# A change to a kernel

A Trainium2 kernel in Tile. Each change is traced through the code before it is run; then its result is given, and at the end why.

## The inputs

From the reference program:

~~~python
D_MODEL = 1024
BATCH = 1
SEQ = 512
DEPTH = 1
HEAD_DIM = 64
FOX_HEADS = 8
NSA_HEADS = 8
NSA_KV_GROUPS = 2
NSA_REP = NSA_HEADS // NSA_KV_GROUPS
CMP_BLOCK = 32
CMP_STRIDE = 16
CMP_HIDDEN = 256
SLC_BLOCK = 64
SLC_TOPK = 16
WINDOW = 512
Q_BLOCK = 128
REL_BUCKETS = 32
REL_MAX_DIST = 128
D_FF = 4 * D_MODEL
RMS_EPS = 1e-6
NEG_INF = -1e30
FORCED_SCORE = 1e4
SCALE = HEAD_DIM ** -0.5
FOX_W = FOX_HEADS * HEAD_DIM
NSA_W = NSA_HEADS * HEAD_DIM
KV_W = NSA_KV_GROUPS * HEAD_DIM
IN_SPLITS = (FOX_W, FOX_W, FOX_W, FOX_HEADS,
             NSA_W, KV_W, KV_W, KV_W, KV_W, KV_W, KV_W, 3 * NSA_HEADS,
             D_MODEL, D_MODEL)
IN_WIDTH = sum(IN_SPLITS)
GRID_W = 64
CTX_LEN = 256
N_HEADS = 8
N_KV_HEADS = 2
HEAD_DIM_2 = 128
ROPE_THETA = 10000.0
CONV_DIM = 512
CONV_WIDTH = 31
FFN_DIM = 2816
FFN_CONV_WIDTH = 3
EPS = 1e-6
Q_DIM = N_HEADS * HEAD_DIM_2
KV_DIM = N_KV_HEADS * HEAD_DIM_2
IN_DIM = Q_DIM + 2 * KV_DIM + 2 * CONV_DIM + 2 * D_MODEL
def setup_inputs(seed=0):
    out = dict(first_inputs(seed))
    for name, value in second_inputs(seed + 1).items():
        if name != "x":
            out[name + "_2"] = value
    return out
def setup_inputs(seed=0):
    import zlib
    import numpy as np
    out = dict(_drawn_inputs(seed))
    spreads = {}
    factors = {'g_attn': 3.253,
     'cmp_pe_k': 6.225,
     'ctx_2': 8.0,
     'c_ctx_2': 3.549,
     'b_mod_2': 2.823,
     'norm1_g_2': 8.0,
     'q_norm_g_2': 8.0,
     'k_norm_g_2': 8.0,
     'conv_dw_b_2': 22.118,
     'conv_ln_g_2': 34.257,
     'conv_ln_b_2': 33.24,
     'norm2_g_2': 8.0,
     'ffn_dw_b_2': 23.131,
     'final_g_2': 9.161}
    for name, (base, spread) in spreads.items():
        noise = np.random.default_rng([zlib.crc32(name.encode()), seed]).standard_normal(out[name].shape)
        drawn = base * np.exp(spread * noise) if base else spread * noise
        out[name] = __import__('jax').numpy.asarray(drawn.astype(out[name].dtype))
    for name, factor in factors.items():
        out[name] = (out[name] * factor).astype(out[name].dtype)
    return out
~~~

## The kernel

This version passes the check below. Parts that the changes do not touch are left out, as marked.

~~~python
from collections import deque
from contextlib import ExitStack, nullcontext
import numpy as np
import concourse.bass as bass
import concourse.tile as tile
from concourse import mybir
F32 = mybir.dt.float32
F32R = mybir.dt.float32r
AF = mybir.ActivationFunctionType
OP = mybir.AluOpType
AX = mybir.AxisListType
PSUM = bass.MemoryType.PSUM
T = 512
D = 1024
NEG = -1e30
P_W = 4
P_TA = 38
P_PT = 2
P_CV0 = 0
P_CV1 = 1.5
P_AHEAD = 80
P_RF = 2.4
P_RN = 0.85
P_RC = 0.8
P_RG = 1.6
P_L1 = 2
P_L2 = 1
P_WU = 11
P_ORD = "q1 k1 g0 g1 q2 k2 g2 g3 q3 k3 g4 g5 ks nq0 kw g6 nq1 g7 g8 nq2 g9 g10 nq3 g11 g12 g13 g14 g15"
P_S2 = 3
EPS = 1e-6
_V = {}
_n = 0
for _name, _w in (("g_attn", 8), ("g_mlp", 8), ("g_final", 8), ("n1", 8), ("n2", 8), ("fin", 8),
                  ("b_mod", 48), ("qg", 1), ("kg", 1), ("dw", 124), ("dwb", 4), ("lng", 4), ("lnb", 4),
                  ("fw", 66), ("fb", 22), ("c", 8), ("cctx", 8), ("pek", 32), ("pev", 32)):
    _V[_name] = (_n, _w)
    _n += _w
NV = _n
class Side:
    def __init__(self):
        self.todo, self.got, self.debt = [], {}, 0.0
    def add(self, name, gen):
        self.todo.append((name, gen))
    def one(self):
        if not self.todo:
            return False
        name, gen = self.todo[0]
        try:
            next(gen)
        except StopIteration as e:
            self.got[name] = e.value
            self.todo.pop(0)
        return True
    def step(self, n):
        self.debt += n
        while self.debt >= 1:
            self.debt -= 1
            if not self.one():
                self.debt = 0.0
    def need(self, name):
        while name not in self.got:
            assert self.one(), name
        return self.got[name]
    def drain(self):
        while self.one():
            pass
def run(gen):
    try:
        while True:
            next(gen)
    except StopIteration as e:
        return e.value
def emit(tc, A, out, dbg=None):
    nc = tc.nc
    dve, act, pe, pool, sp = nc.vector, nc.scalar, nc.tensor, nc.gpsimd, nc.sync
    top = ExitStack()
    cst = top.enter_context(tc.tile_pool(name="cst", bufs=1))
    pw = top.enter_context(tc.tile_pool(name="pw", bufs=P_W))
    px = top.enter_context(tc.tile_pool(name="px", bufs=8))
    sm = top.enter_context(tc.tile_pool(name="sm", bufs=8))
    dr = top.enter_context(tc.tile_pool(name="dr", bufs=1, space=bass.MemoryType.DRAM))
    pacc = top.enter_context(tc.tile_pool(name="pacc", bufs=3, space=PSUM))
    psc = top.enter_context(tc.tile_pool(name="psc", bufs=2, space=PSUM))
    ptp = top.enter_context(tc.tile_pool(name="ptp", bufs=2, space=PSUM))
    pov = top.enter_context(tc.tile_pool(name="pov", bufs=1, space=PSUM))
    def f(ap):
        return ap.bitcast(F32)
    def D_(name, ap):
        if dbg is not None and name in dbg:
            sp.dma_start(dbg[name], ap)
    def table(name, after):
        with tc.issue_after(after.ins):
            act.preload_act_table_set(name)
    vec = cst.tile([128, NV], F32, name="vec")
    ga = cst.tile([128, 8], F32, name="ga")
    sp.dma_start(ga, A["vec"][:, :8])
    ident = cst.tile([128, 128], F32, name="ident")
    ones = cst.tile([128, 128], F32, name="ones")
    dve.memset(ones, 1.0)
    epsT = cst.tile([128, 1], F32, name="epsT")
    dve.memset(epsT, EPS)
    def V(name, i=0, n=1):
        o = _V[name][0]
        return vec[:, o + i:o + i + n]
    def wload(src, kt, n, ahead=True):
        with tc.high_priority(offset=P_AHEAD) if ahead else nullcontext():
            st = pw.tile([128, 1024], F32, tag="st", name="st", bufs=3)
            sp.dma_start(st[:, :kt * n], src)
            wh = pw.tile([128, 1024], F32R, tag="wh", name="wh")
            wl = pw.tile([128, 1024], F32R, tag="wl", name="wl")
            act.copy(wh[:, :kt * n], st[:, :kt * n])
            dve.tensor_sub(wl[:, :kt * n], st[:, :kt * n], f(wh[:, :kt * n]))
        r = "p (k n) -> p k n"
        return (wh[:, :kt * n].rearrange(r, n=n), wl[:, :kt * n].rearrange(r, n=n))
    def mm3(o, l, r, start, stop):
        pe.matmul(o, l[0], r[0], start=start, stop=False)
        pe.matmul(o, l[0], r[1], start=False, stop=False)
        pe.matmul(o, l[1], r[0], start=False, stop=stop)
    def gemm_steps(o, w, rhs, start=True, stop=True):
        n = len(rhs)
        for k in range(n):
            mm3(o, (w[0][:, k, :], w[1][:, k, :]), rhs[k], start and k == 0, stop and k == n - 1)
            if k % 2 and k < n - 1:
                yield
    def gemm_t(*a, **k):
        run(gemm_steps(*a, **k))
    def split(pool_, src, scale=None, tags=("t", "t"), name="s"):
        hi = pool_.tile([128, T], F32R, tag=tags[0], name=name + "h")
        lo = pool_.tile([128, T], F32R, tag=tags[1], name=name + "l")
        if scale is None:
            act.copy(hi, src)
            dve.tensor_sub(lo, src, f(hi))
        else:
            act.activation(hi, src, AF.Copy, scale=scale)
            dve.scalar_tensor_tensor(lo, src, scale, f(hi), op0=OP.mult, op1=OP.subtract)
        return hi, lo
    def scaled_split(src, g):
        hi, lo = hl()
        last[0] = act.activation(hi, src, AF.Copy, scale=g)
        dve.scalar_tensor_tensor(lo, src, g, f(hi), op0=OP.mult, op1=OP.subtract)
        return hi, lo
    last = [None]
    def shifted_split(src, g, r, b):
        t = tt("hx")
        dve.scalar_tensor_tensor(t, src, g, r, op0=OP.mult, op1=OP.mult)
        hi, lo = hl()
        act.activation(hi, t, AF.Identity, bias=b)
        dve.scalar_tensor_tensor(lo, t, b, f(hi), op0=OP.add, op1=OP.subtract)
        return hi, lo
    def hl(name="h"):
        return (px.tile([128, T], F32R, tag="hh", name=name + "h"),
                px.tile([128, T], F32R, tag="hl", name=name + "l"))
    def xt(name="x"):
        return px.tile([128, T], F32, tag="xr", name=name)
    def rstd_from(ps, dst, n=D):
        act.activation(dst, ps, AF.Ln, bias=epsT, scale=1.0 / n)
        return act.activation(dst, dst, AF.Exp, scale=-0.5)
    def newton(r, v):
        dve.tensor_mul(v, v, r)
        dve.tensor_mul(v, v, r)
        dve.tensor_scalar(v, v, -0.5, 1.5, op0=OP.mult, op1=OP.add)
        dve.tensor_mul(r, r, v)
    def colsum(tiles):
        ps = tp_t("cs")
        n = tiles[0].shape[1]
        for i, t in enumerate(tiles):
            pe.matmul(ps[:, :n], ones, t, start=i == 0, stop=i == len(tiles) - 1)
        return ps[:, :n]
    ph = ExitStack()
    pt = ph.enter_context(tc.tile_pool(name="ptA", bufs=P_TA))
    pb = ph.enter_context(tc.tile_pool(name="pbA", bufs=1))
    def tt(name, dt=F32):
        return pt.tile([128, T], dt, tag="t", name=name)
    def acc_t(name="acc"):
        return pacc.tile([128, T], F32, tag="acc", name=name)
    def sc_t(name="sc"):
        return psc.tile([128, T], F32, tag="sc", name=name)
    def tp_t(name="tp"):
        return ptp.tile([128, T], F32, tag="tp", name=name)
    def ov_t(name="ov"):
        return pov.tile([128, T], F32, tag="ov", name=name)
# ... lines 183 to 188 left out
    def first(c):
        for k in (2 * c, 2 * c + 1):
            x = xt()
            sp.dma_start(x, A["xT"][k])
            xs.append(x)
            h.append(scaled_split(x, ga[:, k:k + 1]))
            if k == 2 * c:
                w = wload(A["wnb"][c], 2, 288, ahead=False)
        if c == 1:
            sp.dma_start(vec, A["vec"])
        return w
    NB = pb.tile([128, 4, 288], F32, name="NB")
    rcol = pb.tile([128, 4], F32, name="rcol")
    R = pb.tile([128, T], F32, name="R")
    def nat4(ws, kt, n):
        o = [acc_t(), acc_t(), sc_t("nat"), sc_t("nat")]
        k0 = 0
        for w in ws:
            w = w()
            for k in range(kt):
                for i in range(4):
                    l = tuple(a[:, 128 * i:128 * (i + 1)] for a in h[k0 + k])
                    mm3(o[i][:, :n], l, (w[0][:, k, :], w[1][:, k, :]), k0 + k == 0, k0 + k == 7)
            k0 += kt
        return o
    nbp = nat4([lambda c=c: first(c) for c in range(4)], 2, 288)
    sp.dma_start(ident, A["ident"])
    def proj(j):
        o = acc_t()
        yield from gemm_steps(o, wload(A["w_in"][j], 8, 128), h)
        return o
    def stack_q(j):
        o = yield from proj(j)
        yield
        q = tt("q32")
        dve.scalar_tensor_tensor(q, o, 0.125, R, op0=OP.mult, op1=OP.mult)
        a, b = tt("QSa", F32R), tt("QSb", F32R)
        act.copy(a[0:64, :], q[0:64, :])
        dve.tensor_sub(a[64:128, :], q[0:64, :], f(a[0:64, :]))
        act.copy(b[64:128, :], q[64:128, :])
        dve.tensor_sub(b[0:64, :], q[64:128, :], f(b[64:128, :]))
        return a, b
    def stack_k(j):
# ... lines 232 to 236 left out
        for s in range(2):
            i, u = slice(64 * s, 64 * s + 64), slice(64 - 64 * s, 128 - 64 * s)
            kh, kl = tt("KH", F32R), tt("KL", F32R)
            act.copy(kh[i, :], k[i, :])
# ... lines 241 to 245 left out
    def gate(j, where):
        o = yield from proj(16 + j)
        yield
        za = where("gate")
        dve.tensor_mul(za, o, R)
        act.activation(za, za, AF.Tanh, scale=0.5)
        return za
    ev = [0]
    def evac(o, i):
        ev[0] += 1
        if ev[0] % 2:
            act.copy(o, i)
        else:
            dve.tensor_copy(o, i)
    def attend(QS, K, bias, gate_):
        PT = pb.tile([128, 13, 128], F32, tag="PT", name="PT", bufs=P_PT)
        def turn(i, n, S):
            tp = tp_t()
            for j in range(i + 1):
                pe.transpose(tp[:, 128 * j:128 * (j + 1)], S[:, 128 * j:128 * (j + 1)], ident)
            evac(PT[:, 3 * i:4 * i + 1, :], tp[:, :n].rearrange("p (j q) -> p j q", q=128))
        for i in range(4):
# ... lines 268 to 272 left out
            S = tt("S")[:, :n]
            nm = sm.tile([128, 1], F32, name="nm")
            dve.tensor_tensor_reduce(out=S, in0=sc[:, :n], in1=bias(i), scale=-1.0, scalar=3e38,
                                     op0=OP.add, op1=OP.min, accum_out=nm)
            su = sm.tile([128, 1], F32, name="su")
            act.activation(S, S, AF.Exp, bias=nm, scale=-1.0, accum_out=su)
            rc = sm.tile([128, 1], F32, name="rc")
            dve.reciprocal(rc, su)
            if gate_ is None:
                dve.tensor_scalar(S, S, rc, None, op0=OP.mult)
            else:
                dve.tensor_scalar(S, S, rc, gate_(i), op0=OP.mult, op1=OP.mult)
            late.append(lambda i=i, n=n, S=S: turn(i, n, S))
            yield
        return PT
    def pv(ov, s, v, PT, start, stop):
        for j in range(4):
            pe.matmul(ov[64 * s:64 * s + 64, 128 * j:], v(j), PT[:, 4 * j:10 + j:3, :] if j < 3 else PT[:, 12:13, :],
                      start=start and j == 0, stop=stop and j == 3)
    side = Side()
    late = deque()
    def catch_up(n):
        while len(late) > n:
            late.popleft()()
    def main(gen, rate):
        try:
            while True:
                next(gen)
                side.step(rate)
                cmp_.step(P_RC)
                catch_up(P_L1)
        except StopIteration as e:
            return e.value
    def compress():
        XM = []
        for s, (j, pname) in enumerate(((12, "pek"), (13, "pev"))):
# ... lines 309 to 315 left out
            for g in range(2):
                rows = slice(64 * g, 64 * g + 64)
                for par in range(2):
                    po = slice(64 * par, 64 * par + 64)
                    for half in range(2):
                        src = bass.AP(tensor=c32.tensor, offset=c32[rows, 16 * half + par:].offset,
# ... lines 322 to 326 left out
            XM.append(xm)
        hp = acc_t("hp")[:, :256]
        for c in range(8):
            st = pb.tile([128, 1024], F32, tag="w1", name="w1", bufs=2)
            sp.dma_start(st, A["w1"][c])
            w = st.rearrange("p (m s n) -> p m s n", s=2, n=256)
            for mm in range(2):
# ... lines 334 to 350 left out
        w2 = pb.tile([128, 2, 2, 64], F32, name="w2")
        sp.dma_start(w2, A["w2"])
        yield
        kp = acc_t()
        for b in range(2):
            for s in range(2):
                pe.matmul(kp[64 * s:64 * s + 64, 0:64], w2[:, 0, b, :], hT[:, b, 0:64], start=b == 0, stop=b == 1)
        KC = pb.tile([128, 2, 2, 32], F32R, name="KC")
# ... lines 359 to 361 left out
        VC = pb.tile([64, 2, 64], F32, name="VC")
        for g in range(2):
            vp = acc_t()
            for b in range(2):
                pe.matmul(vp[0:64, 0:64], hV[:, b, g].rearrange("p r c -> p (r c)"), w2[:, 1, b, :],
# ... lines 367 to 369 left out
    O = []
    def fox_bias(hd):
        ps = acc_t()
        pe.matmul(ps, ident[0:8, hd:hd + 1].to_broadcast([8, 128]), cT, start=True, stop=True)
        fa, fb, fc = tt("FBa"), tt("FBb"), tt("FBc")
        FB = [fa[:, 0:128], fb[:, 0:256], fa[:, 128:512], fc]
        for i in range(4):
            n = 128 * (i + 1)
            b = FB[i]
            act.activation(b, ps[:, :n], AF.Identity, bias=cn[:, i, hd:hd + 1], scale=-1.0)
            d = b[:, n - 128:]
            pool.affine_select(out=d, in_=d, pattern=[[-1, 128]], base=0, channel_multiplier=1,
                               compare_op=OP.is_ge, fill=NEG)
        return lambda i: FB[i]
    side.add("q0", stack_q(0))
    side.add("k0", stack_k(4))
    side.step(4)
    for i in range(4):
        act.copy(NB[:, i, :], nbp[i][:, :288])
    ssum = tt("ssum")
    with tc.issue_after(last[0].ins):
        act.activation(ssum, xs[0], AF.Square)
        for k in range(1, 8):
            q = tt("sq")
            act.activation(q, xs[k], AF.Square)
            dve.tensor_add(ssum, ssum, q)
    rstd_from(colsum([ssum]), R)
    side.step(5)
    tp = tp_t()
# ... lines 399 to 401 left out
    for i in range(4):
        dve.tensor_scalar(NB[:, i, :], NB[:, i, :], rcol[:, i:i + 1], None, op0=OP.mult)
    bf = cst.tile([128, 8], F32, name="bf")
    sp.dma_start(bf, bass.AP(tensor=A["b_forget"].tensor, offset=A["b_forget"].offset, ap=[[0, 128], [1, 8]]))
    z = sm.tile([128, 4, 8], F32, name="fz", bufs=1)
    for i in range(4):
        dve.tensor_add(z[:, i, :], NB[:, i, 280:288], bf)
    e = sm.tile([128, 4, 8], F32, name="fe", bufs=1)
    dve.scalar_tensor_tensor(e, z, -1.0, z, op0=OP.mult, op1=OP.min)
    act.activation(e, e, AF.Exp)
    u1 = sm.tile([128, 4, 8], F32, name="fu", bufs=1)
    dve.tensor_scalar(u1, e, 1.0, None, op0=OP.add)
    lu = sm.tile([128, 4, 8], F32, name="fl", bufs=1)
    lln = act.activation(lu, u1, AF.Ln)
    dve.scalar_tensor_tensor(u1, u1, -1.0, e, op0=OP.add, op1=OP.subtract)
    dve.tensor_sub(lu, lu, u1)
    lf = sm.tile([128, 4, 8], F32, name="lf", bufs=1)
    dve.scalar_tensor_tensor(lf, z, 0.0, lu, op0=OP.min, op1=OP.subtract)
    sg = pb.tile([128, 4, 24], F32, name="sg")
    def sigmoid(o, i):
        act.activation(o, i, AF.Tanh, scale=0.5)
        dve.tensor_scalar(o, o, 0.5, 0.5, op0=OP.mult, op1=OP.add)
    sc16 = cst.tile([128, 16], F32, name="sc16")
# ... lines 425 to 429 left out
    cn = pb.tile([128, 4, 8], F32, name="cn")
    cT = tt("cT")[0:8, :]
    revd = dr.tile([8, 128, 640], F32, name="revd")
    def between(c):
        if c == 2:
            cumulate()
        if c == 3:
            spread()
        return wload(A["wfv"][c], 2, 512)
    def cumulate():
        U = tt("U")
        pool.memset(U, 1.0)
        pool.affine_select(out=U, in_=U, pattern=[[1, T]], base=0, channel_multiplier=-1,
                           compare_op=OP.is_ge, fill=0.0)
        ps = acc_t()
        for i in range(4):
            pe.matmul(ps[0:8, 128 * i:], lf[:, i, :], U[:, :T - 128 * i], start=i == 0, stop=i == 3)
# ... lines 447 to 451 left out
    def spread():
        oh = tt("oh")
        sp.dma_start(oh[0:32, :], A["onehot"])
        tb = cst.tile([32, 8], F32, name="tb")
# ... lines 456 to 465 left out
    FV = []
# ... lines 467 to 480 left out
    for p in range(4):
        Q, K = side.need(f"q{p}"), side.need(f"k{p}")
# ... lines 483 to 486 left out
        def fox_out(p=p, PTs=PTs):
            ov = ov_t()
            for s in range(2):
                hd = 2 * p + s
                pv(ov, s, lambda j: FV[j][:, 64 * hd:64 * hd + 64], PTs[s], True, True)
            o = tt("O")
            evac(o, ov)
            O.append(o)
        late.append(fox_out)
    valid = pb.tile([128, 4, 2], F32, name="valid")
# ... lines 497 to 499 left out
    KC, VC = cmp_.need("cmp")
    def cmp_branch(p, Q, BN):
        g = p // 2
        CB = tt("CB")[:, :256].rearrange("p (i s c) -> p i s c", i=4, s=2)
# ... lines 504 to 514 left out
        S = tt("SC")[:, :256]
# ... lines 516 to 519 left out
        m8 = sm.tile([128, 8], F32, name="m8")
# ... lines 521 to 524 left out
        s8 = sm.tile([128, 8], F32, name="s8")
        dve.tensor_reduce(s8, S3, axis=AX.X, op=OP.add)
        r8 = sm.tile([128, 4, 2], F32, name="r8")
# ... lines 528 to 535 left out
        PC = tt("PC")
        act.copy(PC[0:64, :], tp[0:64, :])
        return PC
    def toeplitz(p):
        BN = []
        for s in range(2):
            b = tt("BN")
            sp.dma_start(b, bass.AP(tensor=revd.tensor, offset=revd[2 * p + s, 0:1, 127:].offset,
                                    ap=[[639, 128], [1, T]]))
            BN.append(b)
        return BN
    rate = P_RN
    for p in range(4):
        Q = side.need(f"nq{p}")
        g = p // 2
        BN = toeplitz(p)
        KS = side.need("ks")
        ovs = []
        for br in (1, 2):
            if br == 2:
                KW = side.need("kw")
            for s in range(2):
                hd = 2 * p + s
                PT = main(attend(Q[s], (KS, KW)[br - 1][g] if br == 2 else KS[g], lambda i: BN[s][:, 384 - 128 * i:],
                                 lambda i: sg[:, i, 3 * hd + br:3 * hd + br + 1]), rate)
                o0 = 128 * (br - 1) + 64 * g
                def weigh(s=s, o0=o0, PT=PT, br=br, ovs=ovs):
                    if not ovs:
                        ovs.append(ov_t())
                    pv(ovs[0], s, lambda j: NB[:, j, o0:o0 + 64], PT, br == 1, False)
                late.append(weigh)
                if br == 1 and s == 1:
                    PC = main(cmp_branch(p, Q, BN), rate)
        def nsa_out(g=g, PC=PC, ovs=ovs):
            ov = ovs[0]
            for s in range(2):
                pe.matmul(ov[64 * s:64 * s + 64, :], VC[32 * s:32 * s + 32, g, :], PC[32 * s:32 * s + 32, :],
                          start=False, stop=True)
            o = tt("O")
            evac(o, ov)
            O.append(o)
# ... lines 577 to 584 left out
    M = []
# ... lines 586 to 595 left out
        M.append(split(pt, t[0], scale=0.5, name="m"))
    xr = []
    h = []
    ssum = tt("ssum")
# ... lines 600 to 614 left out
    Ri = px.tile([128, T], F32, name="Ri", bufs=1)
    act.activation(Ri, colsum([ssum]), AF.Identity, bias=epsT, scale=1.0 / D)
# ... lines 617 to 620 left out
    pk = phk.enter_context(tc.tile_pool(name="pk", bufs=1))
    ph = ExitStack()
    pt = ph.enter_context(tc.tile_pool(name="ptB", bufs=10))
    pf = ph.enter_context(tc.tile_pool(name="pfB", bufs=11))
    pc = ph.enter_context(tc.tile_pool(name="pcB", bufs=8))
    MV = cst.tile([128, 48], F32, name="MV")
    MC = cst.tile([128, 16], F32, name="MC")
    def mod_chunk(q, half):
        n = 2 if q < 2 else 1
        a = [tt("ma") for _ in range(n)]
        for k in range(8):
            st = pc.tile([128, T], F32, tag="ms", name="ms", bufs=3)
# ... lines 633 to 649 left out
    def per_feature(name, o, i, g):
        a = cst.tile([128, 8], F32, name=name)
        dve.scalar_tensor_tensor(a, o[:, i:i + 8], 1.0, g, op0=OP.add, op1=OP.mult)
        return a
    def modulation():
        r = {}
        for q in range(6):
            for half in range(2):
                yield from mod_chunk(q, half)
            if q == 1:
                r["A1"] = per_feature("A1", MV, 8, V("n1", 0, 8))
                r["AC"] = per_feature("AC", MC, 8, V("n1", 0, 8))
                AG = cst.tile([128, 8], F32, name="AG")
# ... lines 663 to 667 left out
    def context(AC):
        s = tt("cs")[:, :256]
        for k in range(8):
            x = tt("xc")[:, :256]
            sp.dma_start(x, A["ctxT"][k])
            if k == 0:
                act.activation(s, x, AF.Square)
            else:
                q = tt("sq")[:, :256]
                act.activation(q, x, AF.Square)
                dve.tensor_add(s, s, q)
            yield
        Rc = tt("Rc")[:, :256]
        rstd_from(colsum([s]), Rc)
        yield
        hc = []
        for k in range(8):
            c = pc.tile([128, T], F32R, tag="hc", name="hc")
            x = tt("xc")[:, :256]
            sp.dma_start(x, A["ctxT"][k])
            dve.scalar_tensor_tensor(x, x, AC[:, k:k + 1], Rc, op0=OP.mult, op1=OP.mult)
            act.activation(c[:, :256], x, AF.Identity, bias=MC[:, k:k + 1])
            dve.scalar_tensor_tensor(c[:, 256:], x, MC[:, k:k + 1], f(c[:, :256]), op0=OP.add, op1=OP.subtract)
            hc.append((c[:, :256], c[:, 256:]))
            yield
# ... lines 693 to 696 left out
    for pi, (j0, j1) in enumerate(parts):
        hd = []
        for j in range(j0, j1):
            o = acc_t()
            gemm_t(o, wload(A["w_ff1"][j], 8, 128), h)
            u = tt("u")
            act.activation(u, o, AF.Relu)
            dve.tensor_mul(u, u, u)
            hd.append(split(pf, u, tags=("fh", "fl"), name="f"))
            side.step(1)
        if pi == 2:
            mod = side.need("mod")
            side.add("ctx", context(mod["AC"]))
        for m in range(8):
            o = acc_t()
            cs = ((0, 6), (6, j1 - j0))
            for c0, c1 in cs:
                gemm_t(o, wload(A["w_ff2"][m][:, 128 * (j0 + c0):128 * (j0 + c1)], c1 - c0, 128),
                       hd[c0:c1], start=c0 == 0, stop=c1 == j1 - j0)
            dve.tensor_add(xr[m], xr[m], o)
            side.step(1 if pi < 2 else 3)
            if pi == 2:
                if m == 0:
                    gw = cst.tile([128, 8], F32, name="gw")
                    dve.tensor_mul(gw, V("g_final", 0, 8), V("g_final", 0, 8))
                    dve.tensor_scalar(gw, gw, EPS, None, op0=OP.add)
                    E2 = tt("E2")
                    act.activation(E2, Ri, AF.Square, scale=EPS)
                    s1, s2 = tt("s1"), tt("s2")
                    act.activation(s1, xr[0], AF.Square)
                    dve.tensor_scalar(s2, s1, gw[:, 0:1], None, op0=OP.mult)
                else:
                    q = tt("sq")
                    la = act.activation(q, xr[m], AF.Square)
                    dve.scalar_tensor_tensor(s2, q, gw[:, m:m + 1], s2, op0=OP.mult, op1=OP.add)
                    dve.tensor_add(s1, s1, q)
                if m == 5:
                    table("natural_log_exp_and_others", la)
    hc = side.need("ctx")
    D_("MV", MV)
    D_("MC", MC)
    S1 = pk.tile([128, T], F32, name="S1")
    Rb = pk.tile([128, T], F32, name="Rb")
    dve.scalar_tensor_tensor(Rb, colsum([s2]), 1.0 / D, E2, op0=OP.mult, op1=OP.add)
    act.activation(Rb, Rb, AF.Ln)
    act.activation(Rb, Rb, AF.Exp, scale=-0.5)
    act.copy(S1, colsum([s1]))
    AG = mod["AG"]
    h = [shifted_split(xr[m], AG[:, m:m + 1], Rb, MV[:, m:m + 1]) for m in range(8)]
    D_("h2", f(h[3][0]))
    KC2 = [pk.tile([128, T], F32R, name=f"KC2{g}") for g in range(2)]
    VC2 = [pk.tile([128, T], F32R, name=f"VC2{i}") for i in range(2)]
    def head_sq(o, n, gname):
        qg = tt("qg")[:, :n]
        act.activation(qg, o, AF.Copy, scale=V(gname))
        sq = tt("hsq")[:, :n]
        act.activation(sq, o, AF.Square)
        return qg, sq
    def head_var(sq, n):
        v = tt("hv")[:, :n]
        act.activation(v, colsum([sq]), AF.Identity, bias=epsT, scale=1.0 / 128)
        return v
    def power(v, r):
        act.activation(r, v, AF.Ln)
        act.activation(r, r, AF.Exp, scale=-0.5)
        newton(r, v)
    def head_norm(o, n, gname):
        qg, sq = head_sq(o, n, gname)
        v = head_var(sq, n)
        rs = tt("hrs")[:, :n]
        power(v, rs)
        return qg, rs
    wv = [wload(A["wv2"][c], 4, 256) for c in range(2)]
    for i in range(2):
        o = acc_t()[:, :256]
        for k in range(8):
            mm3(o, tuple(a[:, 128 * i:128 * (i + 1)] for a in hc[k]), tuple(w[:, k % 4, :] for w in wv[k // 4]),
                k == 0, k == 7)
        act.copy(VC2[i][:, :256], o)
        dve.tensor_sub(VC2[i][:, 256:], o, f(VC2[i][:, :256]))
    wk = []
    for g in range(2):
        wk.append(wload(A["w_in2"][8 + g], 8, 128))
        o = acc_t()[:, :256]
        gemm_t(o, wk[g], hc)
        qg, rs = head_norm(o, 256, "kg")
        dve.tensor_mul(qg, qg, rs)
# ... lines 784 to 787 left out
    pt = ph.enter_context(tc.tile_pool(name="ptC", bufs=20))
    phb = ExitStack()
    pb = phb.enter_context(tc.tile_pool(name="pbC", bufs=1))
    CS = pb.tile([128, T], F32, name="CS")
    SN = pb.tile([128, T], F32, name="SN")
    sp.dma_start(CS, A["cos"])
    sp.dma_start(SN, A["sin"])
    KT = [(pb.tile([128, T], F32R, name=f"KTh{g}"), pb.tile([128, T], F32R, name=f"KTl{g}")) for g in range(2)]
    VN = (pb.tile([128, 4, 256], F32R, name="VNh"), pb.tile([128, 4, 256], F32R, name="VNl"))
    def rope(qg):
        r, u = tt("ro"), tt("ru")
        dve.tensor_mul(r, qg, CS)
        dve.tensor_mul(u[0:64, :], qg[64:128, :], SN[64:128, :])
        dve.tensor_mul(u[64:128, :], qg[0:64, :], SN[0:64, :])
        dve.tensor_add(r, r, u)
        return r
    vo = [acc_t(), acc_t(), sc_t("nat"), sc_t("nat")]
    for k in range(8):
        for i in range(4):
            mm3(vo[i][:, :256], tuple(a[:, 128 * i:128 * (i + 1)] for a in h[k]), tuple(w[:, k % 4, :] for w in wv[k // 4]),
                k == 0, k == 7)
    for i in range(4):
        act.copy(VN[0][:, i, :], vo[i][:, :256])
        dve.tensor_sub(VN[1][:, i, :], vo[i][:, :256], f(VN[0][:, i, :]))
    for g in range(2):
        o = acc_t()
        gemm_t(o, wk[g], h)
        qg, rs = head_norm(o, T, "kg")
        r = rope(qg)
# ... lines 817 to 819 left out
    SCL = 128 ** -0.5
    def proj2(j):
        o = acc_t()
        yield from gemm_steps(o, wload(A["w_in2"][j], 8, 128), h)
        return o
    def q_head(hd):
        o = yield from proj2(hd)
        yield
        qg, sq = head_sq(o, T, "qg")
        yield
        v = head_var(sq, T)
        hi, lo = tt("qh", F32R), tt("ql", F32R)
        r = rope(qg)
# ... lines 833 to 838 left out
        v4 = sm.tile([128, 4], F32, name="v4", bufs=2)
        act.copy(v4, tp[:, 0:512:128])
        r4 = sm.tile([128, 2, 4], F32, name="r4", bufs=3)
        power(v4, r4[:, 0, :])
        dve.tensor_scalar(r4[:, 1, :], r4[:, 0, :], -SCL, None, op0=OP.mult)
        dve.tensor_scalar(r4[:, 0, :], r4[:, 0, :], SCL, None, op0=OP.mult)
        return hi, lo, r4
    Ra = tt("Ra")
    act.activation(Ra, Ri, AF.Square, scale=EPS ** 0.5)
    dve.scalar_tensor_tensor(Ra, S1, 1.0 / D, Ra, op0=OP.mult, op1=OP.add)
    rn = tt("rn")
# ... lines 850 to 853 left out
    xd = dr.tile([8, 128, T], F32, name="xd")
    for m in range(8):
        dve.scalar_tensor_tensor(xr[m], xr[m], V("g_final", m), Ra, op0=OP.mult, op1=OP.mult)
        sp.dma_start(xd[m], xr[m])
    D_("x2", xr[3])
    SB = []
    cv = Side()
# ... lines 861 to 886 left out
    gd = dr.tile([16, 128, T], F32, name="gd")
    def gate2(j):
        o = yield from proj2(18 + j)
        yield
        t = tt("graw")
        act.copy(t, o)
        sp.dma_start(gd[j], t)
    O2 = []
    def attend2(hd, Q):
        g = hd // 4
        o32 = xt("O2")
        for half in range(2):
            PH = pb.tile([128, 6, 256], F32R, tag="PH", name="PH", bufs=2)
            PL = pb.tile([128, 6, 256], F32R, tag="PL", name="PL", bufs=2)
            for ii in range(2):
                i = 2 * half + ii
                S = pb.tile([128, 768], F32, tag="S2", name="S2", bufs=P_S2)
                mx = sm.tile([128, 2], F32, name="mx")
                sc = []
                l = tuple(a[:, 128 * i:128 * (i + 1)] for a in Q[:2])
                r4 = Q[2]
                for c, kk, n, off in ((0, (KC2[g][:, :256], KC2[g][:, 256:]), 256, 0), (1, KT[g], 512, 256)):
                    s = sc_t()[:, :n]
                    mm3(s, l, kk, True, True)
                    dve.tensor_reduce(mx[:, c:c + 1], s, axis=AX.X, op=OP.max)
                    sc.append((s, off, n))
                nm = sm.tile([128, 1], F32, name="nm2")
                dve.tensor_scalar(nm, mx[:, 0:1], mx[:, 1:2], r4[:, 1, i:i + 1], op0=OP.max, op1=OP.mult)
                su = sm.tile([128, 2], F32, name="su2")
                for c, (s, off, n) in enumerate(sc):
                    act.activation(S[:, off:off + n], s, AF.Exp, bias=nm, scale=r4[:, 0, i:i + 1], accum_out=su[:, c:c + 1])
                rc = sm.tile([128, 1], F32, name="rc2")
                dve.tensor_add(rc, su[:, 0:1], su[:, 1:2])
                dve.reciprocal(rc, rc)
                act.activation(S, S, AF.Copy, scale=rc)
                def turn(S=S, PH=PH, PL=PL, ii=ii):
                    for c in range(2):
                        tp = tp_t()
                        for j in range(3):
                            pe.transpose(tp[:, 128 * j:128 * (j + 1)], S[:, 384 * c + 128 * j:384 * c + 128 * (j + 1)], ident)
                        t3 = tp[:, :384].rearrange("p (j q) -> p j q", q=128)
                        hi = PH[:, 3 * c:3 * c + 3, 128 * ii:128 * (ii + 1)]
                        act.copy(hi, t3)
                        dve.tensor_sub(PL[:, 3 * c:3 * c + 3, 128 * ii:128 * (ii + 1)], t3, f(hi))
                late.append(turn)
                yield
            def weigh(half=half, PH=PH, PL=PL):
                ov = ov_t()[:, :256]
                for j in range(6):
                    if j < 2:
                        v = (VC2[j][:, 128 * g:128 * (g + 1)], VC2[j][:, 256 + 128 * g:256 + 128 * (g + 1)])
                    else:
                        v = tuple(a[:, j - 2, 128 * g:128 * (g + 1)] for a in VN)
                    mm3(ov, v, (PH[:, j, :], PL[:, j, :]), j == 0, j == 5)
                evac(o32[:, 256 * half:256 * half + 256], ov)
            late.append(weigh)
        O2.append(o32)
    side = Side()
    qs = Side()
    for hd in range(8):
        qs.add(hd, q_head(hd))
    for ch in range(4):
        for i in range(4):
            side.add(f"g{4 * ch + i}", gate2(4 * ch + i))
    qs.need(0)
    for hd in range(8):
        Q = qs.need(hd)
        gen = attend2(hd, Q)
        for _ in range(4):
            next(gen)
            qs.step(2)
            side.step(P_RG)
            cv.step(P_CV1)
            catch_up(P_L2)
        for _ in gen:
            pass
    catch_up(0)
    side.drain()
    cv.drain()
    Y = [cv.got[ch] for ch in range(4)]
# ... lines 967 to 969 left out
    def conv_norm():
# ... lines 971 to 974 left out
        half = cst.tile([128, 8], F32, name="half")
        dve.tensor_scalar(half, V("lng", 0, 8), 0.5, None, op0=OP.mult)
        yield
        mu = tt("mu")
        act.activation(mu, colsum([s1]), AF.Copy, scale=1.0 / 512)
        s2 = tt("s2")
        for j in range(4):
            dve.tensor_sub(Y[j], Y[j], mu)
            if j == 0:
                act.activation(s2, Y[0], AF.Square)
            else:
                q = tt("sq")
                act.activation(q, Y[j], AF.Square)
                dve.tensor_add(s2, s2, q)
        yield
        rs, lv = tt("lrs"), tt("lv")
        act.activation(lv, colsum([s2]), AF.Identity, bias=epsT, scale=1.0 / 512)
        power(lv, rs)
        yield
        for j in range(4):
            dve.tensor_mul(Y[j], Y[j], rs)
            th = tt("th")
            act.activation(th, Y[j], AF.Tanh, bias=half[:, 4 + j:5 + j], scale=half[:, j:j + 1])
            act.activation(Y[j], Y[j], AF.Identity, bias=V("lnb", j), scale=V("lng", j))
            dve.scalar_tensor_tensor(Y[j], th, 1.0, Y[j], op0=OP.add, op1=OP.mult)
            Ys.append(split(pt, Y[j], scale=0.5, name="ys"))
            yield
    cn_ = conv_norm()
    next(cn_)
    phb.close()
    pm = ph.enter_context(tc.tile_pool(name="pmC", bufs=24))
    O2s = [split(pm, o, name="o2") for o in O2]
    def gated(j, y, where):
        za = where.tile([128, T], F32, tag="t", name="za")
        sp.dma_start(za, gd[j])
        la = act.activation(za, za, AF.Tanh, scale=0.5)
        dve.scalar_tensor_tensor(za, za, 1.0, y, op0=OP.add, op1=OP.mult)
        return za, la
    ta = []
    for m in range(8):
        y = acc_t()
        gemm_t(y, wload(A["w_ao"][m], 8, 128), O2s)
        ta.append(gated(2 * m, y, pm)[0])
        next(cn_, None)
    M = []
    for m in range(8):
        y = acc_t()
        gemm_t(y, wload(A["w_co"][m], 4, 128), Ys)
        t, la = gated(2 * m + 1, y, pt)
        dve.tensor_add(t, t, ta[m])
        M.append(split(px, t, scale=0.5, tags=("hh", "hl"), name="m"))
    table("natural_log_exp_and_others", la)
    xr = []
    ssum = tt("ssum")
    for m in range(8):
        x = xt()
        sp.dma_start(x, xd[m])
        xr.append(x)
        o = acc_t()
        gemm_t(o, wload(A["w_out2"][m], 8, 128), M)
        dve.scalar_tensor_tensor(xr[m], o, MV[:, 16 + m:17 + m], xr[m], op0=OP.mult, op1=OP.add)
        if m == 0:
            act.activation(ssum, xr[0], AF.Square)
        else:
            q = tt("sq")
            act.activation(q, xr[m], AF.Square)
            if m < 7:
                dve.tensor_add(ssum, ssum, q)
    R = tt("R")
    rstd_from(colsum([ssum, q]), R)
    A2 = mod["A2"]
    h = [shifted_split(xr[m], A2[:, m:m + 1], R, MV[:, 24 + m:25 + m]) for m in range(8)]
    D_("x3", xr[3])
    ph.close()
    phk.close()
    ph = ExitStack()
    pt = ph.enter_context(tc.tile_pool(name="ptD", bufs=6))
    pf = ph.enter_context(tc.tile_pool(name="pfD", bufs=22))
    hd = []
    for j in range(22):
        o, ob = acc_t(), acc_t()
        wa, wb = wload(A["w_up"][j], 8, 128), wload(A["w_up"][22 + j], 8, 128)
        if j:
            gemm_t(o, wa, h)
            gemm_t(ob, wb, h)
        else:
            for k in range(8):
                for y, w in ((o, wa), (ob, wb)):
                    mm3(y, (w[0][:, k, :], w[1][:, k, :]), h[k], k == 0, k == 7)
        a = tt("a")
        act.copy(a, o)
        y = tt("fy")
        w0 = _V["fw"][0] + 3 * j
        dve.tensor_scalar(y, a, vec[:, w0 + 1:w0 + 2], V("fb", j), op0=OP.mult, op1=OP.add)
        dve.scalar_tensor_tensor(y[:, 1:], a[:, :T - 1], vec[:, w0:w0 + 1], y[:, 1:], op0=OP.mult, op1=OP.add)
        dve.scalar_tensor_tensor(y[:, :T - 1], a[:, 1:], vec[:, w0 + 2:w0 + 3], y[:, :T - 1], op0=OP.mult, op1=OP.add)
        la = act.activation(y, y, AF.Gelu_apprx_tanh)
        dve.tensor_mul(y, y, ob)
        hd.append(split(pf, y, tags=("fh", "fl"), name="f"))
    table("natural_log_exp_and_others", la)
    ssum = tt("ssum")
    for m in range(8):
        o = acc_t()
        for c0, c1 in ((0, 8), (8, 15), (15, 22)):
            gemm_t(o, wload(A["w_down"][m][:, 128 * c0:128 * c1], c1 - c0, 128), hd[c0:c1],
                   start=c0 == 0, stop=c1 == 22)
        dve.scalar_tensor_tensor(xr[m], o, MV[:, 40 + m:41 + m], xr[m], op0=OP.mult, op1=OP.add)
        if m == 0:
            act.activation(ssum, xr[0], AF.Square)
        else:
            q = tt("sq")
            act.activation(q, xr[m], AF.Square)
            if m < 7:
                dve.tensor_add(ssum, ssum, q)
    R = tt("R")
    rstd_from(colsum([ssum, q]), R)
    for m in range(8):
        dve.scalar_tensor_tensor(xr[m], xr[m], V("fin", m), R, op0=OP.mult, op1=OP.mult)
        sp.dma_start(out[m], xr[m])
    ph.close()
    top.close()
def _tw(w):
    k, n = w.shape
    return w.reshape(k // 128, 128, n // 128, 128).transpose(2, 1, 0, 3).reshape(n // 128, 128, k)
def _cols(v):
    return v.reshape(-1, 128).T
def _kchunks(w, kt):
    k, n = w.shape
    return w.reshape(k // (128 * kt), kt, 128, n).transpose(0, 2, 1, 3).reshape(-1, 128, kt * n)
def _onehot():
    dist = 511 - np.arange(512)
    nf = np.maximum(dist, 16).astype(np.float32)
    logb = 16 + (np.log(nf / np.float32(16)) / np.float32(np.log(8.0)) * np.float32(16)).astype(np.int32)
    b = np.where(dist < 16, dist, np.minimum(logb, 31))
    return (b[None, :] == np.arange(32)[:, None]).astype(np.float32)
def _rope():
    inv = (np.float32(10000.0) ** (-np.arange(0, 64, 2, dtype=np.float32) / np.float32(64))).astype(np.float32)
    t = np.arange(T)
    r, c = (t // 64).astype(np.float32), (t % 64).astype(np.float32)
    ang = np.concatenate([r[:, None] * inv, c[:, None] * inv], axis=1).T
    cs, sn = np.cos(ang).astype(np.float32), np.sin(ang).astype(np.float32)
    return np.concatenate([cs, cs]), np.concatenate([sn, -sn])
def prepare(a):
    a = {k: np.asarray(v) for k, v in a.items()}
    w = a["w_in"][0]
    off = np.cumsum((512, 512, 512, 8, 512, 128, 128, 128, 128, 128, 128, 24, 1024, 1024))[:-1]
    fq, fk, fv, fl, nq, kc, vc, ksl, vsl, kwn, vwn, ng, ga, gb = np.split(w, off, axis=1)
    gab = np.stack([ga.reshape(D, 8, 128), gb.reshape(D, 8, 128)], axis=2).reshape(D, 2048)
    r = {}
    r["xT"] = a["x"][0].T.reshape(8, 128, T)
    r["w_in"] = _tw(np.concatenate([fq, fk, nq, kc, vc, ksl, kwn, gab], axis=1))
    r["wfv"] = _kchunks(fv, 2)
    r["wnb"] = _kchunks(np.concatenate([vsl, vwn, ng, fl], axis=1), 2)
    r["b_forget"] = a["b_forget"][0]
    r["rel"] = a["rel_bias_table"]
    r["onehot"] = _onehot()
    r["ident"] = np.eye(128, dtype=np.float32)
    w1 = np.stack([a["cmp_w1_k"][0], a["cmp_w1_v"][0]]).reshape(2, 8, 2, 128, 256)
    r["w1"] = w1.transpose(1, 3, 2, 0, 4).reshape(8, 128, 1024)
    r["w2"] = np.stack([a["cmp_w2_k"][0].reshape(2, 128, 64), a["cmp_w2_v"][0].reshape(2, 128, 64)]).transpose(2, 0, 1, 3)
    r["w_br"] = _tw(np.concatenate([a["w_br_fox"][0], a["w_br_nsa"][0]], axis=0))
# ... lines 1136 to 1150 left out
    r["w_co"] = _tw(a["w_conv_out_2"][0])
    r["w_out2"] = _tw(a["w_out_2"][0])
    r["w_up"] = _tw(a["w_up_2"][0])
    r["w_down"] = _tw(a["w_down_2"][0])
    r["cos"], r["sin"] = _rope()
    pe = {n: np.tile(a[s][0].T, (2, 1)) for n, s in (("pek", "cmp_pe_k"), ("pev", "cmp_pe_v"))}
    cols = {
        "g_attn": _cols(a["g_attn"][0]), "g_mlp": _cols(a["g_mlp"][0]), "g_final": _cols(a["g_final"]),
        "n1": _cols(a["norm1_g_2"][0]), "n2": _cols(a["norm2_g_2"][0]), "fin": _cols(a["final_g_2"]),
        "b_mod": _cols(a["b_mod_2"][0]), "qg": a["q_norm_g_2"][0][perm][:, None], "kg": a["k_norm_g_2"][0][perm][:, None],
        "dw": a["conv_dw_w_2"][0].reshape(31, 4, 128).transpose(2, 1, 0).reshape(128, 124),
        "dwb": _cols(a["conv_dw_b_2"][0]), "lng": _cols(a["conv_ln_g_2"][0]), "lnb": _cols(a["conv_ln_b_2"][0]),
# ... lines 1163 to 1166 left out
def kernel(**inputs):
    import concourse.bacc as _bacc
    from concourse.bass_utils import run_bass_kernel_spmd as _run
    nc = _bacc.Bacc("TRN2", target_bir_lowering=False, num_devices=1)
    arrays = {f"in_{n}": v for n, v in prepare(inputs).items()}
    A = {n[3:]: nc.dram_tensor(n, v.shape, mybir.dt.from_np(v.dtype), kind="ExternalInput").ap()
         for n, v in arrays.items()}
    out = nc.dram_tensor("out_0", (8, 128, T), F32, kind="ExternalOutput").ap()
    with tile.TileContext(nc) as tc:
        emit(tc, A, out)
    r = _run(nc, [arrays], core_ids=[0])
    return np.ascontiguousarray(r.results[0]["out_0"].reshape(1, D, T).transpose(0, 2, 1))
~~~

## The check

Each version is built for the chip and then run in the instruction-level simulator with its race detector on. The run must end, and the outputs must be finite and agree with the reference within bounds. A version can fail by a data race, a semaphore race, a deadlock, NaN or inf, wrong values, a read of memory that it has not written, or a refusal by the build. The simulator fills memory that was never written with NaN and refuses most reads of bytes that still belong to an earlier tile. Tile gives a tile its slot at its first write; tiles of one tag take their slots in the order in which the code first writes them, while other ready work may be reordered; a deadlock over slots is found when the kernel is built. The race detector takes semaphore waits and drains, with what follows from them, as order. Queue order serves between TensorE's matmuls and transposes, except in the row-tile case below; on another engine it does not order a compute instruction's write after an earlier compute instruction's read, whatever the distance. It also counts as data races, when nothing orders them, two engines on one PSUM bank and 32-partition quadrant, reads included; two matmuls from different row tiles of one tiling mode into one bank and quadrant; and two Pool instructions in which different Q7 cores both read or both write the same 16 partitions, the cores being counted from each operand's start partition. A wait on an engine's compute instruction covers its earlier compute instructions. Most reads of SBUF or PSUM bytes last written under another tensor's name are refused, padding included.

## Change 1, to the kernel above

~~~diff
--- before.py
+++ after.py
@@ -25,6 +25,10 @@
 P_RG = 1.6
 P_L1 = 2
 P_L2 = 1
+P_HA = 4
+P_BA = 3
+P_BS = 2
+P_BT = 2
 P_WU = 11
 P_ORD = "q1 k1 g0 g1 q2 k2 g2 g3 q3 k3 g4 g5 ks nq0 kw g6 nq1 g7 g8 nq2 g9 g10 nq3 g11 g12 g13 g14 g15"
 P_S2 = 3
@@ -80,10 +84,10 @@
     px = top.enter_context(tc.tile_pool(name="px", bufs=8))
     sm = top.enter_context(tc.tile_pool(name="sm", bufs=8))
     dr = top.enter_context(tc.tile_pool(name="dr", bufs=1, space=bass.MemoryType.DRAM))
-    pacc = top.enter_context(tc.tile_pool(name="pacc", bufs=3, space=PSUM))
-    psc = top.enter_context(tc.tile_pool(name="psc", bufs=2, space=PSUM))
-    ptp = top.enter_context(tc.tile_pool(name="ptp", bufs=2, space=PSUM))
-    pov = top.enter_context(tc.tile_pool(name="pov", bufs=1, space=PSUM))
+    pacc = top.enter_context(tc.tile_pool(name="pacc", bufs=P_BA, space=PSUM))
+    psc = top.enter_context(tc.tile_pool(name="psc", bufs=P_BS, space=PSUM))
+    ptp = top.enter_context(tc.tile_pool(name="ptp", bufs=P_BT, space=PSUM))
+    pov = top.enter_context(tc.tile_pool(name="pov", bufs=8 - P_BA - P_BS - P_BT, space=PSUM))
     def f(ap):
         return ap.bitcast(F32)
     def D_(name, ap):
@@ -1024,26 +1028,54 @@
         dve.tensor_add(t, t, ta[m])
         M.append(split(px, t, scale=0.5, tags=("hh", "hl"), name="m"))
     table("natural_log_exp_and_others", la)
+    halves = (slice(0, 256), slice(256, 512))
+    def add_squared(m, o, g0, c, ssum):
+        dve.scalar_tensor_tensor(xr[m][:, c], o[:, c], MV[:, g0 + m:g0 + m + 1], xr[m][:, c], op0=OP.mult, op1=OP.add)
+        if m == 0:
+            act.activation(ssum[:, c], xr[m][:, c], AF.Square)
+            return None
+        q = tt("sq")
+        act.activation(q[:, c], xr[m][:, c], AF.Square)
+        if m < 7:
+            dve.tensor_add(ssum[:, c], ssum[:, c], q[:, c])
+        return q
+    def last_two(gemm, g0, ssum, R):
+        os = {m: acc_t() for m in (6, 7)}
+        for c in halves:
+            for m in (6, 7):
+                gemm(m, os[m], c)
+                q = add_squared(m, os[m], g0, c, ssum)
+            rstd_from(colsum([ssum[:, c], q[:, c]]), R[:, c])
+            yield c
     xr = []
     ssum = tt("ssum")
     for m in range(8):
         x = xt()
         sp.dma_start(x, xd[m])
         xr.append(x)
+    for m in range(6):
         o = acc_t()
         gemm_t(o, wload(A["w_out2"][m], 8, 128), M)
-        dve.scalar_tensor_tensor(xr[m], o, MV[:, 16 + m:17 + m], xr[m], op0=OP.mult, op1=OP.add)
-        if m == 0:
-            act.activation(ssum, xr[0], AF.Square)
-        else:
-            q = tt("sq")
-            act.activation(q, xr[m], AF.Square)
-            if m < 7:
-                dve.tensor_add(ssum, ssum, q)
+        add_squared(m, o, 16, slice(0, T), ssum)
+    wo = {m: wload(A["w_out2"][m], 8, 128) for m in (6, 7)}
     R = tt("R")
-    rstd_from(colsum([ssum, q]), R)
     A2 = mod["A2"]
-    h = [shifted_split(xr[m], A2[:, m:m + 1], R, MV[:, 24 + m:25 + m]) for m in range(8)]
+    h = [hl() for _ in range(8)]
+    def normed(m, c):
+        t = tt("hx")
+        b = MV[:, 24 + m:25 + m]
+        dve.scalar_tensor_tensor(t[:, c], xr[m][:, c], A2[:, m:m + 1], R[:, c], op0=OP.mult, op1=OP.mult)
+        act.activation(h[m][0][:, c], t[:, c], AF.Identity, bias=b)
+        dve.scalar_tensor_tensor(h[m][1][:, c], t[:, c], b, f(h[m][0][:, c]), op0=OP.add, op1=OP.subtract)
+    gen = last_two(lambda m, o, c: gemm_t(o[:, c], wo[m], [(a[:, c], b[:, c]) for a, b in M]), 16, ssum, R)
+    next(gen)
+    for m in range(P_HA):
+        normed(m, halves[0])
+    next(gen)
+    for m in range(P_HA, 8):
+        normed(m, halves[0])
+    for m in range(8):
+        normed(m, halves[1])
     D_("x3", xr[3])
     ph.close()
     phk.close()
@@ -1058,9 +1090,10 @@
             gemm_t(o, wa, h)
             gemm_t(ob, wb, h)
         else:
-            for k in range(8):
-                for y, w in ((o, wa), (ob, wb)):
-                    mm3(y, (w[0][:, k, :], w[1][:, k, :]), h[k], k == 0, k == 7)
+            for c in halves:
+                for k in range(8):
+                    for y, w in ((o, wa), (ob, wb)):
+                        mm3(y[:, c], (w[0][:, k, :], w[1][:, k, :]), tuple(a[:, c] for a in h[k]), k == 0, k == 7)
         a = tt("a")
         act.copy(a, o)
         y = tt("fy")
@@ -1073,24 +1106,21 @@
         hd.append(split(pf, y, tags=("fh", "fl"), name="f"))
     table("natural_log_exp_and_others", la)
     ssum = tt("ssum")
-    for m in range(8):
+    def down(m, o, c):
+        for c0, c1 in ((0, 8), (8, 15), (15, 22)):
+            if c.start == 0:
+                wd[m, c0] = wload(A["w_down"][m][:, 128 * c0:128 * c1], c1 - c0, 128)
+            gemm_t(o[:, c], wd[m, c0], [(a[:, c], b[:, c]) for a, b in hd[c0:c1]], start=c0 == 0, stop=c1 == 22)
+    wd = {}
+    for m in range(6):
         o = acc_t()
-        for c0, c1 in ((0, 8), (8, 15), (15, 22)):
-            gemm_t(o, wload(A["w_down"][m][:, 128 * c0:128 * c1], c1 - c0, 128), hd[c0:c1],
-                   start=c0 == 0, stop=c1 == 22)
-        dve.scalar_tensor_tensor(xr[m], o, MV[:, 40 + m:41 + m], xr[m], op0=OP.mult, op1=OP.add)
-        if m == 0:
-            act.activation(ssum, xr[0], AF.Square)
-        else:
-            q = tt("sq")
-            act.activation(q, xr[m], AF.Square)
-            if m < 7:
-                dve.tensor_add(ssum, ssum, q)
+        down(m, o, slice(0, T))
+        add_squared(m, o, 40, slice(0, T), ssum)
     R = tt("R")
-    rstd_from(colsum([ssum, q]), R)
-    for m in range(8):
-        dve.scalar_tensor_tensor(xr[m], xr[m], V("fin", m), R, op0=OP.mult, op1=OP.mult)
-        sp.dma_start(out[m], xr[m])
+    for c in last_two(down, 40, ssum, R):
+        for m in range(8):
+            dve.scalar_tensor_tensor(xr[m][:, c], xr[m][:, c], V("fin", m), R[:, c], op0=OP.mult, op1=OP.mult)
+            sp.dma_start(out[m][:, c], xr[m][:, c])
     ph.close()
     top.close()
 def _tw(w):
~~~

### Trace

1. The diff, hunk by hunk.
 - Constants `P_HA`, `P_BA`, `P_BS`, `P_BT` = 4, 3, 2, 2 are added.
 - The PSUM pools take those counts, and `pov` takes `8 - P_BA - P_BS - P_BT`.
 - `halves`, `add_squared` and `last_two` are new. `add_squared` touches `xr[m]`, `ssum`, a new `sq` tile and an `acc` bank by column slice. `last_two` holds two `acc` banks and writes `R` by halves.
 - The `w_out2` loop loads all eight `xr` first, runs m = 0..5 whole, then 6 and 7 by halves with weights `wo` held. `h` is declared with `hl()` and written by `normed` in halves (tags `hh`, `hl`, `t`).
 - The j = 0 up-projection is split by column halves in banks `o` and `ob`.
 - The `w_down` loop uses `down`, with weights held in `wd[m, c0]` (tags `wh`, `wl`). The final scaling and output DMA go by halves.

2. PSUM space: 3 + 2 + 2 + (8 − 7) = 8 banks, and `pov` keeps 1. The sizes equal the old ones. No SBUF pool changes its `bufs` or tile sizes, so no space sum is needed.

3. Names and closures. `add_squared` reads `xr`, which is set to `[]` after the definition and before the call, so the new list is used. `tt` uses `pt`, which is ptC in the first use and ptD in the second. `down` uses `wd`, bound before the first call. `MV[:, g0 + m:g0 + m + 1]` with g0 = 16 and 40 gives the columns of the removed lines. All names resolve.

4. Values of the sum of squares. At m = 0, `ssum[:, c]` is written over all 512 columns. For m = 1..5 the whole tile is added. In half 0, m = 6 adds `q[:, 0:256]`; m = 7 skips the addition and returns its `q`. Then `colsum([ssum[:, c], q[:, c]])` sums both with n = 256. Half 1 repeats on 256:512 with new `sq` tiles. Is an unwritten half of a `sq` tile read? Every read uses the same `c` as its Square, so the NaN half is never touched. `R[:, c]` is written before it is read, for each half.

5. Accumulation in one bank. Half 0 of `os[6]` runs start to stop on columns 0:256, then half 1 starts on 256:512 of the same bank. The Trainium skill's PSUM page says `first_mm` clears bits over the whole 2 KiB bank and not data. Does that damage half 0? Its group of 8 × 3 matmuls is already closed, and only its data is read afterwards; the pair in one bank keeps its order. The same holds for j = 0: `o` and `ob` are different banks, and inside each the k loop 0..7 of half 0 ends before half 1 starts. Groups open at once lie in different banks.

6. A bank conflict? DVE reads `o[:, 0:256]` of `os[6]` in `add_squared` while PE could write 256:512 of that bank. Both accesses belong to one tile, and Tile serialises a same-bank pair of two engines within a tensor. PE half 1 of m = 6 therefore waits for that DVE read. ACT does not read `os`. The `colsum` bank is its own `tp` tile, written by PE and read by ACT behind the ordinary dependence.

7. `h` against `M`. `px` has 8 slots for `hh` and 8 for `hl`, and `M` fills all 8 of each. `normed(0..3, halves[0])` is traced before the half 1 gemms that still read `M`. Does h[0] wait for something that waits for h[0]? The first write of `h[0][0]` needs M[0] released, after the half 1 gemms for m = 6 and 7. Those need `wo` (2 of 4 weight slots, loaded earlier), `os[6]`, `os[7]` and the half 0 DVE reads; none needs `h`. The later `sq` tiles of half 1 share tag `t` with four `hx` tiles: `ssum`, `R`, four `hx` and a few `sq` are far below 20. The waiting is one-way, so it resolves.

8. `acc` slots: `os[6]` and `os[7]` hold two of three. At j = 0, `o` takes the third and `ob` needs `os[6]`, whose last read is `add_squared` of half 1. That read does not depend on the up-projection. All eight `xr` DMAs come before the gemms; `xr` has 8 slots, and their previous holders, the `O2` tiles, are last read by the `O2s` splits.

9. `down` weights: the serious suspicion. `wh` and `wl` have `P_W` = 4 slots. For m = 0..5 each chunk is read once. In `last_two`, half 0 loads (6,0), (6,8), (6,15), (7,0), (7,8), (7,15), and half 1 reads all six again. After (7,0) the four slots are full. The fifth, (7,8), needs (6,0) released, whose last readers are the half 1 gemms of m = 6, written after the half 0 gemm of (7,8). If PE kept code order this would be a cycle.

10. Does the dependence graph itself contain a cycle? The half 1 gemm of (6,0) needs: `wd[6,0]`, already loaded; `hd`, complete; `os[6]` with half 0 closed and read by DVE. That DVE read writes `xr[6][:, 0:256]`; nothing there depends on m = 7. It does not need R, `colsum` or any `sq` of half 1. So it is ready while the half 0 matmul of (7,8) is not, because the `act.copy` into that `wh` has no slot. Tile places ready work by priority and fixes first-write order within a tag; no new tile of a tag is first written by the half 1 gemm, as `os[6]` already has its bank. It can go ahead; (6,0) is freed and (7,8) loads. Likewise (6,8) is freed by its half 1 gemm for (7,15).

11. Other tags in that stretch. `st` has 3 slots and (7,8), (7,15) occupy two while waiting. `acc` keeps `os[6]` and `os[7]`. In ptD, 6 slots of `t`: `ssum`, sq(6,h0), sq(7,h0), `R`, sq(6,h1), sq(7,h1) make exactly six even with none released, and the earlier `a`, `fy` tiles end with the up loop. sq(6,h1) is first written after `R`, which waits for half 0 of m = 7, but the half 1 gemms that free the weights do not wait for sq(6,h1). No ring closes.

12. Interleaving across banks in step 10: half 0 of m = 7 stays open in `os[7]` while half 1 of m = 6 runs in `os[6]`. The zero regions are separate banks, so the sum in `os[7]` is kept.

13. Legality. Moving operands of 256 F32R columns already occur, as in `hc`. Output slices start at byte 0 or 1024 of the bank. `f(h[m][0][:, c])` is a 4-byte bitcast of a slice. ACT and DVE write SBUF in fp32 or F32R. `out[m][:, c]` over the two halves covers every output element once. `h` is read whole for j ≥ 1, after both halves of all eight tiles are written: indices 0..3 then 4..7 for half 0, then 0..7 for half 1.

14. `conv_norm`, partly left out, finishes before this region uses its results; its unseen lines play no part in the finding.

15. Weighing. No value, bank or uninitialised-read fault was found. The riskiest access is the write of the fifth held `wh` tile in `down`, with four slots for six live weights. It closes through the half 1 gemm of m = 6, whose inputs are all available (`gemm_t(o[:, c], wd[m, c0], ...)`), if the scheduler moves it ahead as ready work. The remaining risk is a deadlock at build should that reordering not occur. The forecast is a pass, with deadlock as the alternative.

Verdict before the run: it passes the check (chance of passing: 66 in 100).

### Result

The version passed the check.

## Why change 1 passed

A near version deadlocked:

~~~text
DeadlockException: Deadlock detected!
Tile w1_1477 (needed by I-1478, InstDMACopy from kernel.py::334) is waiting for a slot of tag 'w1' (without tag= or offset=, a tile's tag is its name) of pool 'pbA' (bufs=2); all of that tag's slots are held by w1_1382, w1_1435.
Tile acc_505 (needed by I-506, InstMatmult from kernel.py::449) is waiting for a slot of tag 'acc' (without tag= or offset=, a tile's tag is its name) of pool 'pacc' (bufs=2); all of that tag's slots are held by acc_438, acc_439.
[cut]
~~~

From that version to this one (the hunks that bear on the fault; 4 others are left out):

~~~diff
--- before.py
+++ after.py
@@ -26,7 +26,8 @@
 P_L1 = 2
 P_L2 = 1
-P_BA = 2
+P_HA = 4
+P_BA = 3
 P_BS = 2
-P_BT = 3
+P_BT = 2
 P_WU = 11
 P_ORD = "q1 k1 g0 g1 q2 k2 g2 g3 q3 k3 g4 g5 ks nq0 kw g6 nq1 g7 g8 nq2 g9 g10 nq3 g11 g12 g13 g14 g15"
~~~

The place the near version's run points at is `cumulate`. `nat4` opens four banks at once, `o = [acc_t(), acc_t(), sc_t("nat"), sc_t("nat")]`, and calls its weight functions with those sums unfinished. `between(c)` calls `cumulate()` at c == 2, whose `ps = acc_t()` needs a third `acc` slot. The `nat4` tiles are released only after they are read into the `FV` tiles, which share tag `t` with `cT`; `cT` is first written earlier in the code, from `ps`, so by the order within a tag those reads come behind `cumulate`. (The call passing `between` is left out, but the message's line 449 is the `pe.matmul` in `cumulate`: line 446 above, plus the near version's three added constants.)

The near version has `P_BA = 2`. Its message says `acc_505`, a matmult, waits while `acc_438` and `acc_439` hold all of pool `pacc` (bufs=2). The wait of `w1_1477` likely follows, as `compress` also takes `acc` tiles. With `P_BA = 3` the third slot exists; 3 + 2 + 2 + 1 fills the eight banks. The kernel before the change had the same `bufs=3`.

The new code's own risk is `down`: six held weights over four `wh` slots. Half 1 of m = 6 needs no later weight, so as ready work it can run ahead and free slots. The rule on slots and reordering is the one stated under "The check".

On a chip. No chip run of this version is shown, and a pass in the simulator leaves that open.

The trace in hindsight. Steps 9 and 10 decided it: after `(7,0)` the four `wh` slots are full, and `(6,0)` and `(6,8)` are freed by half 1 of m = 6 for `(7,8)` and `(7,15)`. The pass settles the doubt in step 15, "should that reordering not occur". Step 2 compared the bank counts with the old ones and so covered `pacc`, but never named `cumulate` as the place needing three `acc` slots. Step 14 set the left-out lines of `conv_norm` aside, and nothing in the run speaks against that. The passing version has neither deadlock.

To carry over. When a change makes PSUM pool counts adjustable, count the tiles of each tag that stay open together, including those taken by functions called inside an open accumulation loop. For weights held beyond their slots, check that the release depends on no later weight that still waits for a slot.
